# A change to a kernel

A Trainium2 kernel in raw Bass. Each change is traced through the code before it is run; then its result is given, and at the end why.

## The inputs

From the reference program:

~~~python
D_MODEL = 1024
BATCH = 1
SEQ = 256
DEPTH = 1
HEAD_DIM = 128
N_HEADS_MOBA = 8
N_HEADS_GDN = 8
MOBA_WIDTH = N_HEADS_MOBA * HEAD_DIM
GDN_WIDTH = N_HEADS_GDN * HEAD_DIM
MOBA_BLOCK = 256
MOBA_TOPK = 3
MOBA_Q_CHUNK = 32
GDN_CHUNK = 64
CONV_WIDTH = 4
ROPE_THETA = 10000.0
D_FF = -(-8 * D_MODEL // (3 * 256)) * 256
PLE_DIM = 256
EPS = 1e-6
IN_SIZES = (MOBA_WIDTH, MOBA_WIDTH, MOBA_WIDTH, 3 * GDN_WIDTH, GDN_WIDTH,
            N_HEADS_GDN, N_HEADS_GDN, D_MODEL, D_MODEL)
IN_SPLITS = tuple(int(s) for s in np.cumsum(IN_SIZES)[:-1])
IN_WIDTH = int(sum(IN_SIZES))
MEM_LEN = 256
DA_HEADS = 4
DA_QK_DIM = 64
DA_V_DIM = 2 * DA_QK_DIM
DA_WIDTH = DA_HEADS * DA_V_DIM
QK_WIDTH = DA_HEADS * 2 * DA_QK_DIM
POOL_WINDOWS = (2, 4, 8, 16)
POOL_GROUPS = len(POOL_WINDOWS)
POOL_WIDTH = D_MODEL - DA_WIDTH
POOL_GROUP_DIM = POOL_WIDTH // POOL_GROUPS
MIX_WIDTH = DA_WIDTH + POOL_WIDTH
IN_WIDTH_2 = 2 * QK_WIDTH + DA_WIDTH + POOL_WIDTH
ROPE_THETA_2 = 500000.0
def setup_inputs(seed=0):
    out = dict(first_inputs(seed))
    for name, value in second_inputs(seed + 1).items():
        if name != "x":
            out[name + "_2"] = value
    return out
def setup_inputs(seed=0):
    import zlib
    import numpy as np
    out = dict(_drawn_inputs(seed))
    spreads = {}
    factors = {'g_mix_pre_2': 4.329,
     'lambda_q1_2': 8.0,
     'lambda_k1_2': 4.389,
     'lambda_q2_2': 3.741,
     'lambda_k2_2': 2.784,
     'g_subln_2': 8.0,
     'g_mix_post_2': 5.521,
     'g_x_pre_2': 6.352,
     'g_mem_2': 4.304,
     'g_x_post_2': 19.439,
     'g_ffn_pre_2': 12.866,
     'g_ffn_post_2': 31.523}
    for name, (base, spread) in spreads.items():
        noise = np.random.default_rng([zlib.crc32(name.encode()), seed]).standard_normal(out[name].shape)
        drawn = base * np.exp(spread * noise) if base else spread * noise
        out[name] = __import__('jax').numpy.asarray(drawn.astype(out[name].dtype))
    for name, factor in factors.items():
        out[name] = (out[name] * factor).astype(out[name].dtype)
    return out
~~~

## The kernel

This version passes the check below. Parts that the changes do not touch are left out, as marked.

~~~python
from contextlib import ExitStack
import numpy as np
import concourse.bass as bass
from concourse import mybir
F32 = mybir.dt.float32
F32R = mybir.dt.float32r
I32 = mybir.dt.int32
ALU = mybir.AluOpType
ACT = mybir.ActivationFunctionType
AX = mybir.AxisListType
P = 128
SEQ = 256
# ... lines 13 to 16 left out
GH = 4
# ... lines 18 to 24 left out
HALF = P // 2
LAM_INIT = 0.2
WINDOWS = (2, 4, 8, 16)
RAW, SPLIT = 4, 6
# ... lines 29 to 41 left out
    row, col = i[:, None], i[None, :]
# ... lines 43 to 68 left out
    def mark(self, *name):
        self.n += 1
        if name:
            self.names[name] = self.n
        return self.sem, 1
# ... lines 74 to 110 left out
    def columns(m, c0, n=512):
        per = UNIT // n
# ... lines 113 to 139 left out
    for step in SCHEDULE:
        if step in EMBEDDED:
# ... lines 142 to 147 left out
def build(nc, a, out, known):
# ... lines 149 to 154 left out
    for n, (step, j, _) in enumerate(UNITS):
# ... lines 156 to 175 left out
    with ctx:
# ... lines 177 to 179 left out
        at = [base]
# ... lines 181 to 202 left out
        TOKENS = [P, NT, GH, HD]
# ... lines 204 to 207 left out
        C = big("C", 24, [P, 3 * GH, SEQ])
# ... lines 209 to 213 left out
        T = big("T", 60, [P, NT, GH, HALF])
        Td = big("Td", 62, [P, NT, GH, HALF])
        TT = big("TT", 64, TOKENS)
        X = big("X", 68, [P, NT, GH, HALF])
# ... lines 218 to 226 left out
        AT = big("AT", 86, TOKENS)
# ... lines 228 to 231 left out
        S = big("S", 72, [P, GH, HD])
# ... lines 233 to 279 left out
        ident, tri, ones = square(0), square(1), square(2)
# ... lines 281 to 334 left out
        Q = [ctx.enter_context(nc.psum_tensor(f"Q{n}", [P, 512], F32)) for n in range(4)]
        diff_banks = [[Q[0], Q[1], Q[2]], [Q[3], L[0], L[2]]]
        tensor_done, scalar_done, vector_done = sem("tensor_done"), sem("scalar_done"), sem("vector_done")
# ... lines 338 to 340 left out
        PE = Done(tensor_done, known.get("pe"))
        AC = Done(scalar_done, known.get("act"))
# ... lines 343 to 348 left out
        def fed(step, units=None):
# ... lines 350 to 358 left out
        def conv_bank(gr, part, ct):
            if (gr, part) == (0, 0):
                return L[ct][:, 0:SEQ]
            pair = Q[2:4] if (gr, part) == (0, 1) else L[2 * (part % 2):2 * (part % 2) + 2]
            return pair[ct // 2][:, (ct % 2) * SEQ:(ct % 2 + 1) * SEQ]
        @block.sync
        def _(sp):
            for t in range(NT):
                sp.dma_start(x0[:, t, :], a["x"][0][t * P:(t + 1) * P, :]).then_inc(landed[f"x{t}"], 16)
            for n, (step, _, src) in enumerate(UNITS):
                if n >= RAW:
                    sp.wait_ge(w_lo_there, n - RAW + 1)
                dst = raw[:, n % RAW, :].rearrange("p (k n) -> p k n", k=src.shape[1])
                sp.dma_start(dst, src).then_inc(w_landed[n % RAW], 16)
# ... lines 373 to 397 left out
        def _(pe):
            mm, turn = nc.tensor.matmul, nc.tensor.transpose
# ... lines 400 to 431 left out
            def row_piece(step, j, t, c, sH, sL, k_tiles):
# ... lines 433 to 441 left out
                elif j == k_tiles - 1:
                    last.then_inc(*PE.mark(step, "bank", 2 * t + c))
# ... lines 444 to 513 left out
            def skewed_columns(first, second, first_banks, second_banks):
# ... lines 515 to 517 left out
                column_unit(first[0], first[1], first_banks, tiles=(0,))
                turn_half(source, 0, 1)
                column_unit(first[0], first[1] + 1, first_banks, tiles=(0,))
                bank_free(source, 0, 1)
                column_unit(second[0], second[1], second_banks, tiles=(0,))
                wait_low(source, 0, 1)
                for j in range(2, 4):
                    column_unit(first[0], first[1] + j, first_banks, tiles=(0,))
                turn_half(source, 1, 0)
                column_unit(second[0], second[1] + 1, second_banks, tiles=(0,))
                wait_low(source, 1, 0)
                bank_free(source, 1, 0)
                column_unit(first[0], first[1], first_banks, tiles=(1,))
                turn_half(source, 1, 1)
                column_unit(first[0], first[1] + 1, first_banks, tiles=(1,))
                bank_free(source, 1, 1)
                for j in range(2):
                    column_unit(second[0], second[1] + j, second_banks, tiles=(1,), used=0)
                wait_low(source, 1, 1)
                column_unit(first[0], first[1] + 2, first_banks, tiles=(1,))
                column_unit(first[0], first[1] + 3, first_banks, tiles=(1,), used=3)
# ... lines 539 to 564 left out
            def turn_tiles(step, src, tiles, ready):
                for j in tiles:
                    for t in range(NT):
                        pe.wait_ge(*ready(j, t))
                        for i in range(2):
                            last = turn(Q[j][:, i * SEQ + t * P:i * SEQ + (t + 1) * P],
                                        src[:, t, (2 * j + i) * P:(2 * j + i + 1) * P], ident)
                    last.then_inc(*PE.mark(step, "turned", j))
            def turn_half(source, t, half):
# ... lines 574 to 583 left out
                for i in range(4):
                    last = turn(Q[2 * t + half][:, i * P:(i + 1) * P], src[:, t, (4 * half + i) * P:(4 * half + i + 1) * P], ident)
                last.then_inc(*PE.mark(source, "turned", t, half))
            def wait_low(source, t, half):
                pe.wait_ge(*VE(source, "lo", t, half))
            def turn_embedding():
                pe.wait_ge(landed["p"], 16)
                pe.wait_ge(*VE(("mem",), "lo", 3))
                for i in range(2):
                    for t in range(NT):
                        last = turn(Q[3][:, i * SEQ + t * P:i * SEQ + (t + 1) * P], pt[:, t, i * P:(i + 1) * P], ident)
                last.then_inc(*PE.mark(("p",), "turned"))
# ... lines 596 to 606 left out
            def heads2(part):
                for pair in range(2):
                    b = 2 * part + pair
                    for i in range(2):
                        for t in range(NT):
                            hh = 2 * pair + i
                            last = turn(Q[b][:, i * SEQ + t * P:i * SEQ + (t + 1) * P],
                                        qk2[:, t, part, 2 * hh:2 * hh + 2, :].rearrange("p m d -> p (m d)"), ident)
                    last.then_inc(*PE.mark(("heads2",), "turned", b))
            def keys(step, banks, between=None):
                for pair in range(2):
                    if pair and between:
                        between()
                    for k in range(KD):
                        n0 = NUMBER[step, k // 2]
                        if pair == 0 and k % 2 == 0:
                            pe.wait_ge(w_lo_there, n0 + 1)
                        wH, wL = unit(n0, 2)
                        for ct in (pair, pair + 2):
                            bank = banks[ct // 2][:, (ct % 2) * SEQ:(ct % 2 + 1) * SEQ]
                            sH, sL = wH[:, k % 2, ct * P:(ct + 1) * P], wL[:, k % 2, ct * P:(ct + 1) * P]
                            mm(bank, sH, mH[:, k, :], start=k == 0, stop=False)
                            mm(bank, sH, mL[:, k, :], start=False, stop=False)
                            last = mm(bank, sL, mH[:, k, :], start=False, stop=k == KD - 1)
                        if pair == 1 and k % 2 == 1:
                            last.then_inc(w_used, 1)
            def turn_probs(j, bank):
                pe.wait_ge(*VE(("probs",), "probs", min(j, 1), GH - 1))
                for i in range(GH):
                    last = turn(bank[:, i * P:(i + 1) * P], pd[:, i, j * P:(j + 1) * P], ident)
                last.then_inc(*PE.mark(("probs",), "probs turned", j))
# ... lines 638 to 640 left out
            def cross_turn(t):
                for half in range(2):
# ... lines 643 to 645 left out
                    for i in range(4):
                        last = turn(Q[half][:, i * P:(i + 1) * P], cq[:, t, (4 * half + i) * P:(4 * half + i + 1) * P], ident)
                    last.then_inc(*PE.mark(("cross",), "turned", t, half))
            def cross_scores(t):
                step = ("cross",)
                for i in range(GH):
# ... lines 652 to 656 left out
                    bank = L[2 * t + i // 2][:, (i % 2) * SEQ:(i % 2 + 1) * SEQ]
                    for k in range(2):
                        last = mm(bank, cqT[:, 2 * i + k, t * P:(t + 1) * P], xkT[:, 2 * i + k, :], start=k == 0, stop=k == 1)
                    if i % 2:
                        last.then_inc(*PE.mark(step, "scores", t, i // 2))
            def cross_probs(t):
                step = ("cross",)
                for j in range(2):
# ... lines 665 to 667 left out
                    for i in range(GH):
                        last = turn(Q[2 * t + j][:, i * P:(i + 1) * P], cp[:, t, i, j * P:(j + 1) * P], ident)
                    last.then_inc(*PE.mark(step, "probs turned", t, j))
# ... lines 671 to 682 left out
            def conv(gr, part, inside_=None):
# ... lines 684 to 704 left out
                for pair in range(1 if late else 0, 2):
                    for k in range(KD):
                        if pair == 0 and k == 2 and inside_:
                            inside_()
                        if pair == 0 and k % 2 == 0:
                            pe.wait_ge(w_lo_there, n0 + k // 2 + 1)
                        wH, wL = unit(n0 + k // 2, 2)
                        for ct in (pair, pair + 2):
                            bank = conv_bank(gr, part, ct)
                            sH, sL = wH[:, k % 2, ct * P:(ct + 1) * P], wL[:, k % 2, ct * P:(ct + 1) * P]
                            mm(bank, sH, uH[:, k, :], start=k == 0, stop=False)
                            mm(bank, sH, uL[:, k, :], start=False, stop=False)
                            last = mm(bank, sL, uH[:, k, :], start=False, stop=k == KD - 1)
                        if pair == 1 and k % 2 == 1:
# ... lines 719 to 750 left out
            for step in SCHEDULE:
                kind = step[0]
                if kind == "u":
# ... lines 754 to 756 left out
                    pe.wait_ge(landed["ident"], 16)
                    pe.wait_ge(landed["cwr"], 16)
                    pe.wait_ge(landed["ln0"], 16)
                    turn(L[3][:, 0:n], cwr[0:n, :], ident[0:n, 0:n]).then_inc(*PE.mark(step, "taps"))
                    warm(5)
                    for t in range(NT):
                        for j in range(4):
                            pe.wait_ge(*(VE(step, "scaled", 1, j) if t == 1 and j < 2 else AC(step, "scaled", t, j // 2)))
                            for i in range(2):
                                last = turn(Q[j][:, i * SEQ + t * P:i * SEQ + (t + 1) * P], xn0[:, t, (2 * j + i) * P:(2 * j + i + 1) * P], ident)
                            if t == 1:
                                last.then_inc(*PE.mark(step, "turned", j))
                elif step in INSIDE:
                    continue
# ... lines 771 to 777 left out
                elif kind == "rates":
                    pe.wait_ge(*VE(("ba",), "turned"))
                    for t in range(NT):
                        last = turn(Q[1][:, t * 16:t * 16 + 16], baT[0:16, t * P:(t + 1) * P], ident[0:16, 0:16])
# ... lines 782 to 787 left out
                elif kind == "tok":
                    gr = step[1]
                    for part in range(3):
                        for t in range(NT):
# ... lines 792 to 799 left out
                            for i in range(GH):
                                last = turn(Q[b % 3][:, i * P:(i + 1) * P], C[:, part * GH + i, t * P:(t + 1) * P], ident)
                            last.then_inc(*PE.mark(step, "turned", part, t))
# ... lines 803 to 818 left out
                elif kind == "feat":
# ... lines 820 to 825 left out
                    for b, (what, t) in enumerate(lots):
# ... lines 827 to 831 left out
                        for i in range(GH):
                            last = turn(Q[b % 3][:, i * P:(i + 1) * P], src[what](t, i), ident)
                        last.then_inc(*PE.mark(step, "turned", b))
# ... lines 835 to 843 left out
                elif kind == "att":
                    gr = step[1]
                    for b in range(4):
                        part, pair = b // 2, b % 2
                        pe.wait_ge(*VE(("moba", gr, part), "rope", 1))
                        pe.wait_ge(*VE(("feat", gr), "attn", 1, 1))
                        for i in range(2):
                            for t in range(NT):
                                last = turn(Q[b][:, i * SEQ + t * P:i * SEQ + (t + 1) * P], mtok[:, part, t, 2 * pair + i, :], ident)
                        last.then_inc(*PE.mark(step, "turned", b))
# ... lines 854 to 864 left out
                    for b, j in enumerate((0, 1, 2)):
                        if b == 1:
                            fill(step, 3, (0,))
                        pe.wait_ge(*VE(step, "probs", 2 if b else 0))
                        for i in range(GH):
                            last = turn(Q[b][:, i * P:(i + 1) * P], pr[:, i, j * P:(j + 1) * P], ident)
                        last.then_inc(*PE.mark(step, "probs turned", b))
                    fill(step, 3, (1,))
                    pe.wait_ge(*AC(("moba", gr, 2), "v", 1))
                    pe.wait_ge(*AC(step, "probs", 2))
                    for i in range(GH):
                        bank = Q[3 if i < 2 else 0]
                        c0 = (i % 2) * SEQ
                        mm(bank[:, c0:c0 + SEQ], mtok[:, 2, 0, i, :], prT[:, i, 0:SEQ], start=True, stop=False)
                        last = mm(bank[:, c0 + P:c0 + SEQ], mtok[:, 2, 1, i, :], prT[:, i, SEQ:3 * P], start=False, stop=True)
                        if i % 2:
                            last.then_inc(*PE.mark(step, "out", i // 2))
                elif kind in ("proj_b", "w_out", "ple_gate", "xq", "xo"):
                    skewed_rows(step)
                elif kind == "inv":
                    gr = step[1]
                    fill(step, 0)
                    diagonal = [slice(0, HALF), slice(HALF, P)]
                    def tiles(bank, i):
                        return [bank[d, i * HALF:(i + 1) * HALF] for d in diagonal]
                    def turn_blocks(bank, src, t):
                        for i in range(GH):
# ... lines 892 to 897 stand in the diff
                        turn_blocks(Q[t], Td, t).then_inc(*PE.mark(step, "T0", t))
                    fill(step, 1)
                    for l in range(1, LEVELS):
                        A = [Q[2], Q[3], Q[0], Q[1]] if l % 2 else Q
# ... lines 902 to 929 stand in the diff
                    iv = ("inv", gr)
                    fill(iv, LEVELS, (1,))
                    pe.wait_ge(*VE(iv, "TT", LEVELS - 1, 1))
                    for t in range(NT):
                        for i in range(GH):
                            last = mm(Q[t][:, i * P:(i + 1) * P], TT[:, t, i, :], tok[:, t, 2, i, :], start=True, stop=True)
                        last.then_inc(*PE.mark(step, "u", t))
                    for i in range(GH):
                        last = mm(Q[2][:, i * P:(i + 1) * P], kbe[:, i, :], TT[:, 1, i, :], start=True, stop=True)
                    last.then_inc(*PE.mark(step, "wT"))
                    pe.wait_ge(*AC(step, "u", 0))
                    for i in range(GH):
                        last = mm(Q[3][:, i * P:(i + 1) * P], kdec[:, i, :], vn[:, 0, i, :], start=True, stop=True)
                    last.then_inc(*PE.mark(step, "S"))
                    for i in range(GH):
                        last = mm(Q[0][:, i * P:(i + 1) * P], aT[:, 0, i, :], vn[:, 0, i, :], start=True, stop=True)
                    last.then_inc(*PE.mark(step, "o", 0))
                    pe.wait_ge(*AC(step, "S"))
                    for i in range(GH):
                        last = mm(Q[2][:, i * P:(i + 1) * P], wT[:, i, :], S[:, i, :], start=True, stop=True)
# ... lines 950 to 972 left out
                elif kind == "ffn":
# ... lines 974 to 978 left out
                    if c == 0:
                        skewed_columns((step, 0), (step, half), [L[0], L[2]], [L[1], L[3]])
                        continue
                    for j in range(half):
                        column_unit(step, j, [Q[0], Q[1]] if c == 1 else [L[0], L[2]], n)
                    if c > 0:
                        prev = ("ffn", blk, c - 1)
                        pe.wait_ge(*VE(prev, "hidden", 1))
                        for j in range(2):
                            for i in range(2):
                                for t in range(NT):
                                    last = turn(Q[2 * (c % 2) + j][:, i * SEQ + t * P:i * SEQ + (t + 1) * P],
                                                hm[:, t, (2 * j + i) * P:(2 * j + i + 1) * P], ident)
                            last.then_inc(*PE.mark(prev, "turned", j))
                    for j in range(half, 2 * half):
                        column_unit(step, j, [L[1], L[3]] if c < 5 else [Q[1], Q[0]], n)
                elif kind == "down":
# ... lines 996 to 999 left out
                    for k in range(KF - TAIL):
                        if k == 1:
                            pe.wait_ge(*VE(prev, "hidden", 1))
                            for i in range(2):
                                for t in range(NT):
                                    last = turn(Q[0][:, i * SEQ + t * P:i * SEQ + (t + 1) * P], hm[:, t, i * P:(i + 1) * P], ident)
                            last.then_inc(*PE.mark(prev, "turned", 0))
# ... lines 1007 to 1022 left out
                elif kind == "in2":
# ... lines 1024 to 1026 left out
                    elif c == 3:
# ... lines 1028 to 1032 left out
                        turn(Q[3][:, 0:4], psr[:, :], ident[0:4, 0:4]).then_inc(*PE.mark(("pool",), "scale"))
# ... lines 1034 to 1051 left out
                elif kind == "diff":
                    pe.wait_ge(*AC(("heads2",), "heads", 3))
                    banks = diff_banks
                    for i in range(GH):
                        for m in range(2):
                            d = slice(64 * m, 64 * m + 64)
# ... lines 1058 to 1061 left out
                    for i in range(GH):
                        for m in range(2):
                            d = slice(64 * m, 64 * m + 64)
# ... lines 1065 to 1086 left out
                elif kind == "dnorm":
                    for j in range(4):
                        column_unit(("xkv", 2), j, [Q[0], Q[3]], sH=mH, sL=mL)
                    for t in range(NT):
                        pe.wait_ge(*VE(step, "da", t * GH + GH - 1))
                        for i in range(GH):
                            last = turn(Q[1 + t][:, i * P:(i + 1) * P], da[:, t, i, :], ident)
                        last.then_inc(*PE.mark(step, "turned", t))
# ... lines 1095 to 1113 left out
        def _(act):
            made = [0]
            copy, actf = nc.scalar.copy, nc.scalar.activation
            def split_up_to(n):
                while made[0] < min(n, len(UNITS)):
# ... lines 1119 to 1130 left out
                    copy(halves[SLOT[u]][0], raw[:, u % RAW, :]).then_inc(w_hi_there, 1)
                    made[0] += 1
            def hi_wide(step, dst, tiles=range(4)):
                for j in tiles:
                    act.wait_ge(*PE(step, "turned", j))
                    copy(dst[:, 2 * j:2 * j + 2, :], Q[j][:].rearrange("p (k n) -> p k n", k=2)).then_inc(*AC.mark(step, "hi", j))
            def hi_half(step, t, half):
                act.wait_ge(*PE(step, "turned", t, half))
                copy(uH[:, 4 * half:4 * half + 4, t * P:(t + 1) * P], Q[2 * t + half][:].rearrange("p (k n) -> p k n", k=4)).then_inc(*AC.mark(step, "hi", t, half))
# ... lines 1140 to 1143 left out
            def keys_out(c, banks):
                step = ("xkv", c)
                act.wait_ge(*fed(step))
                for b in range(2):
                    copy(xkT[:, 4 * c + 2 * b:4 * c + 2 * b + 2, :], banks[b][:].rearrange("p (k n) -> p k n", k=2)).then_inc(*AC.mark(step, b))
            def values_out(c, banks):
                step = ("xkv", c)
                act.wait_ge(*fed(step))
                for t in range(NT):
                    copy(xv[:, t, (c - 2) * 512:(c - 1) * 512], banks[t][:]).then_inc(*AC.mark(step, t))
            def heads2(part):
                dst = dkT if part else dqT
                for pair in range(2):
                    b = 2 * part + pair
                    act.wait_ge(*PE(("heads2",), "turned", b))
                    actf(dst[:, 2 * pair:2 * pair + 2, :], Q[b][:].rearrange("p (h d) -> p h d", h=2), ACT.Copy,
                         scale=1.0 if part else 0.125).then_inc(*AC.mark(("heads2",), "heads", b))
            def cross_heads(t):
                act.wait_ge(*PE(("cross",), "turned", t, 1))
# ... lines 1163 to 1169 left out
            def cross_probs(t):
                for j in range(2):
                    act.wait_ge(*PE(("cross",), "probs turned", t, j))
                    copy(cpT[:, j, :, t * P:(t + 1) * P], Q[2 * t + j][:].rearrange("p (h d) -> p h d", h=GH)).then_inc(*AC.mark(("cross",), "probs", t, j))
            def cross_hi(t):
                for c in range(2):
                    act.wait_ge(*PE(("cross",), "out", t, c))
                    copy(uH[:, 4 * c:4 * c + 4, t * P:(t + 1) * P], Q[2 * t + c][:].rearrange("p (h d) -> p h d", h=4)).then_inc(*AC.mark(("cross",), "hi", t, c))
            def kept(what, t, c):
                act.wait_ge(*VE(("norm", what), "next", t, c))
                copy(h[:, t, c * 512:(c + 1) * 512], L[2 * t + c][:]).then_inc(*AC.mark(("norm", what), "kept", t, c))
# ... lines 1181 to 1183 left out
            def row_sum(what, b):
                t, c = b // 2, b % 2
                src_step = SOURCE[what]
                act.wait_ge(*(PE(src_step, "bank", b) if b < 3 else fed(src_step)))
                cc = slice(c * 512, (c + 1) * 512)
# ... lines 1189 to 1196 left out
            def load(name, dst, src, *waits, **how):
                for wt in waits:
                    act.wait_ge(*wt)
                act.dma_start(dst, src, **how).then_inc(landed[name], 16)
            def parameters(what):
                done = VE(("norm", what), "next", 1, 1)
                if what == "mix":
# ... lines 1204 to 1207 left out
                    for n, v_ in enumerate(("lambda_q1_2", "lambda_k1_2", "lambda_q2_2", "lambda_k2_2")):
# ... lines 1209 to 1225 left out
            load("ident", table[:, 0:P], a["table"][:, 0:P])
# ... lines 1227 to 1229 left out
            for step in SCHEDULE:
# ... lines 1231 to 1235 left out
                if kind == "u":
# ... lines 1237 to 1243 left out
                    for half in range(2):
                        cc = slice(half * 512, (half + 1) * 512)
# ... lines 1246 to 1249 left out
                    for j in (1, 3):
                        act.wait_ge(*PE(step, "turned", j))
# ... lines 1252 to 1282 left out
                elif kind == "tok":
                    def token_major(part, t):
                        act.wait_ge(*PE(step, "turned", part, t))
                        if part == 0 and t == 0 and step[1] == 1:
                            act.wait_ge(*PE(("scan", 0), "o", 1))
                        copy(tok[:, t, part, :, :], Q[(part * NT + t) % 3][:].rearrange("p (h d) -> p h d", h=GH)).then_inc(*AC.mark(step, "out", part, t))
# ... lines 1289 to 1310 left out
                elif kind == "moba":
                    _, gr, part = step
                    if part == 2:
# ... lines 1314 to 1316 left out
                        for t in range(NT):
                            copy(mtok[:, 2, t, :, :], L[2 + t][:].rearrange("p (h d) -> p h d", h=GH)).then_inc(*AC.mark(step, "v", t))
                elif kind == "feat":
# ... lines 1320 to 1322 left out
                    for b in range(7):
                        if b == 3:
                            fill(step, 1)
                        act.wait_ge(*PE(step, "turned", b))
                        copy(outs[b], Q[b % 3][:].rearrange("p (h d) -> p h d", h=GH)).then_inc(*AC.mark(step, "out", b))
                    fill(step, 2)
                    fill(step, 3)
                elif kind == "att":
                    gr = step[1]
                    outs = [qTa[:, 0:2, :], qTa[:, 2:4, :], kTa[:, 0:2, :], kTa[:, 2:4, :]]
                    for b in range(4):
                        act.wait_ge(*PE(step, "turned", b))
# ... lines 1335 to 1342 left out
                                p_, q_ = pr[:, i, P:3 * P], Q[1 + i // 2][:, (i % 2) * SEQ:(i % 2 + 1) * SEQ]
                            n_ = t * GH + i
                            act.wait_ge(*VE(step, "max", 1 + i // 2 if t else 0))
                            actf(p_, q_, ACT.Exp, bias=nm[:, n_:n_ + 1], accum_out=rs[:, n_:n_ + 1]).then_inc(*AC.mark(step, "exp", t, i))
                    for i in range(1, 4):
                        fill(step, i)
                    for b in range(3):
                        act.wait_ge(*PE(step, "probs turned", b))
                        copy(prT[:, :, b * P:(b + 1) * P], Q[b][:].rearrange("p (h d) -> p h d", h=GH)).then_inc(*AC.mark(step, "probs", b))
                    for b in range(2):
                        act.wait_ge(*PE(step, "out", b))
                        copy(yH[:, gr * GH + 2 * b:gr * GH + 2 * b + 2, :], Q[3 if b == 0 else 0][:].rearrange("p (h d) -> p h d", h=2)).then_inc(*AC.mark(step, "hi", b))
                elif kind in ("z", "ga", "gb"):
                    c = step[1]
                    act.wait_ge(*fed(step))
                    dst = {"z": z, "ga": gs, "gb": gsb}[kind]
                    fn = ACT.Silu if kind == "z" else ACT.Sigmoid
                    banks = {"z": ((0, 1), (2, 3)), "ga": ((0, 1), (0, 1)), "gb": ((2, 3), (0, 1))}[kind][c]
                    for t in range(NT):
                        last = actf(dst[:, t, c * 512:(c + 1) * 512], L[banks[t]][:], fn)
                    last.then_inc(*AC.mark(step))
                elif kind == "inv":
                    fill(step, 0)
                    def blocks(bank):
                        return bank[:, 0:GH * HALF].rearrange("p (h d) -> p h d", h=GH)
                    for t in range(NT):
                        act.wait_ge(*PE(step, "T0", t))
                        copy(T[:, t], blocks(Q[t])).then_inc(*AC.mark(step, "T", 0, t))
                    for l in range(1, LEVELS):
                        fill(step, l)
                        if l > 1:
                            for t in range(NT):
                                act.wait_ge(*PE(step, "turned", l, t))
                                bank = Q[t] if l % 2 else Q[2 + t]
                                if l < LEVELS - 1:
                                    copy(Td[:, t], blocks(bank)).then_inc(*AC.mark(step, "TT", l, t))
                                else:
                                    for d in (slice(0, HALF), slice(HALF, P)):
                                        last = copy(TT[d, t, :, d], blocks(bank)[d])
                                    last.then_inc(*AC.mark(step, "TT", l, t))
                    fill(step, LEVELS)
                elif kind == "scan":
                    for t in range(NT):
                        act.wait_ge(*PE(step, "u", t))
                        copy(vn[:, t], Q[t][:].rearrange("p (h d) -> p h d", h=GH)).then_inc(*AC.mark(step, "u", t))
                    act.wait_ge(*PE(step, "wT"))
                    copy(wT[:], Q[2][:].rearrange("p (h d) -> p h d", h=GH)).then_inc(*AC.mark(step, "wT"))
                    act.wait_ge(*PE(step, "S"))
                    copy(S[:], Q[3][:].rearrange("p (h d) -> p h d", h=GH)).then_inc(*AC.mark(step, "S"))
                    gr = step[1]
                    for t in range(NT):
                        act.wait_ge(*PE(step, "o", t))
                        ot = Q[t][:].rearrange("p (h d) -> p h d", h=GH)
                        actf(sq[t][:], ot, ACT.Square).then_inc(*AC.mark(step, "sq", t))
                    if gr == 1:
                        load("mem", mem[:], tokens(a["mem_2"][0]), PE(("scan", 1), "o", 1), VE(("scan", 1), "sum", 1))
                        load("lnm", lnm[:], a["g_mem_2"].rearrange("(k p) -> p k", p=P), VE(("inv", 1), "TT", LEVELS - 1, 1),
                             allow_slow_non_contiguous=True)
                elif kind == "yb":
                    for i in range(KD):
                        if i >= 4:
                            hi_half(step, (i - 4) // 2, i % 2)
                        fill(step, i)
# ... lines 1406 to 1422 left out
                elif kind == "down":
                    prev = ("ffn", step[1], 5)
                    if step[1] == 1:
# ... lines 1426 to 1428 left out
                        for j in range(4):
                            act.wait_ge(*PE(("mem",), "turned", j))
# ... lines 1431 to 1435 left out
                        act.wait_ge(*PE(("p",), "turned"))
                        copy(pH[:], Q[3][:].rearrange("p (k n) -> p k n", k=2)).then_inc(*AC.mark(("p",), "hi"))
# ... lines 1438 to 1449 left out
                elif kind == "norm":
# ... lines 1451 to 1456 left out
                    if what == "ffn2":
# ... lines 1458 to 1460 left out
                        copy(hg[:, 0, 0:512], L[3][:]).then_inc(*AC.mark(("norm", what), "last"))
                        continue
# ... lines 1463 to 1491 left out
                elif kind == "ffn":
# ... lines 1493 to 1508 left out
                    for c_ in todo:
# ... lines 1510 to 1520 left out
                        for j in range(2 if c_ < 5 else 1):
                            act.wait_ge(*PE(prev, "turned", j))
                            bank = Q[2 * ((c_ + 1) % 2) + j]
                            copy(hH[:, 4 * c_ + 2 * j:4 * c_ + 2 * j + 2, :], bank[:].rearrange("p (k n) -> p k n", k=2)).then_inc(*AC.mark(prev, "hi", j))
                    split_up_to(FREED[consumed - 1] - 1)
                elif kind == "in2":
                    c = step[1]
                    def projected(t):
                        src = L[(0, 1, 1, 0)[c] + 2 * t][:]
                        if c < 2:
                            dst, src = qk2[:, t, c, :, :], src.rearrange("p (h d) -> p h d", h=2 * GH)
                        elif c == 2:
                            dst, src = v2[:, t, :, :], src.rearrange("p (h d) -> p h d", h=GH)
                        else:
                            dst = u2[:, t, :]
                        actf(dst, src, ACT.Copy, scale=rstd_h[:, t:t + 1]).then_inc(*AC.mark(step, t))
                    if c == 0:
                        split_past(step, 1)
                        for t in range(NT):
                            act.wait_ge(*VE(("next", "ple"), "rstd", t))
                            cc = slice(t * ROPE2, (t + 1) * ROPE2)
# ... lines 1542 to 1550 left out
                    else:
                        if c == 2:
                            split_past(step, 1)
                            heads2(1)
                            for b in range(2):
                                act.wait_ge(*PE(("pool",), "pooled", b))
                                copy(poolT[:, 2 * b:2 * b + 2, :], L[2 * b][:].rearrange("p (k n) -> p k n", k=2)).then_inc(*AC.mark(("pool",), "pooled", b))
# ... lines 1558 to 1583 left out
                elif kind == "xkv":
                    c = step[1]
                    if c == 1:
                        for b in range(3):
                            act.wait_ge(*PE(("probs",), "probs turned", b))
                            copy(pdT[:, :, b * P:(b + 1) * P], Q[3 if b == 1 else 0][:].rearrange("p (h d) -> p h d", h=GH)).then_inc(*AC.mark(("probs",), "probs", b))
# ... lines 1590 to 1604 left out
                elif kind == "dnorm":
                    split_past(("xkv", 2), 3)
                    for t in range(NT):
                        act.wait_ge(*PE(step, "turned", t))
                        copy(uH[:, 0:4, t * P:(t + 1) * P], Q[1 + t][:].rearrange("p (k n) -> p k n", k=4)).then_inc(*AC.mark(step, "hi", t))
                    values_out(2, [Q[0], Q[3]])
                    split_freed(("out2",), KD - TAIL - 1)
                elif kind == "xq":
                    split_freed(step, KD - TAIL - 1)
                    def queries(t, c):
                        act.wait_ge(*(PE(step, "bank", 2 * t + c) if 2 * t + c < 3 else fed(step)))
# ... lines 1616 to 1643 left out
        def _(dve):
# ... lines 1645 to 1662 left out
            def rsqrt(dst, src, *name, bank=None):
                n = src.shape[1]
                t_ = rt[:, 0:n]
                y = dst if bank is None else bank[:, 0:n]
                ts(y.bitcast(I32), src.bitcast(I32), -0.5, 1597463007.0, ALU.mult, ALU.add)
                for i in range(3):
                    stt(t_, src, -0.5, y, ALU.mult, ALU.mult)
                    tt(t_, t_, y, ALU.mult)
                    stt(dst if i == 2 else y, t_, 1.5, y, ALU.add, ALU.mult, *(name if i == 2 else ()))
            def rsqrt_one(dst, src, *name):
                y, t_, u_ = dst, rt[:, 0:1], rt[:, 1:2]
# ... lines 1674 to 1684 left out
            def lo_wide(step, dH, dL, tiles=range(4)):
                for j in tiles:
# ... lines 1687 to 1689 left out
            def heads(bank, n=GH):
                return bank[:].rearrange("p (h d) -> p h d", h=n)
# ... lines 1692 to 1714 left out
            def added(what, t, half):
                post, pre = RES[what]
                step = ("norm", what)
                b, cc = 2 * t + half, slice(half * 512, (half + 1) * 512)
# ... lines 1719 to 1727 left out
            def scaled(what, t, half):
                if RES[what][1]:
                    b, cc = 2 * t + half, slice(half * 512, (half + 1) * 512)
# ... lines 1731 to 1736 left out
            def roped(step, t):
                _, gr, part = step
                if t == 0:
                    dve.wait_ge(*fed(step))
                    if gr == 1 and part == 0:
                        dve.wait_ge(*PE(("att", 0), "turned", 3))
# ... lines 1743 to 1754 left out
            for step in SCHEDULE:
                kind = step[0]
                if kind == "u":
# ... lines 1758 to 1766 left out
                    for j in range(2):
                        cc = slice(j * SEQ, (j + 1) * SEQ)
                        vector_next(V.tensor_scalar(xn0[:, 1, cc], x0[:, 1, cc], rstd0[:, 1:2], None, ALU.mult), step, "scaled", 1, j)
                    for j in range(4):
                        if j % 2:
                            dve.wait_ge(*AC(step, "hi", 2 * j + 1))
                        else:
                            dve.wait_ge(*PE(step, "turned", j))
# ... lines 1775 to 1785 left out
                elif kind == "ba":
                    dve.wait_ge(*PE(step))
                    v(V.tensor_copy(baT[0:16, :], Q[0][0:16, 0:SEQ]), step, "turned")
                elif kind == "rates":
                    dve.wait_ge(*PE(step))
                    v(V.tensor_copy(ba, Q[1][:, 0:32]), step, "ba")
                    a_, b_ = Q[1][:, 32:48], Q[2][:, 0:16]
                    av = a_.rearrange("p (t n) -> p t n", t=NT)
# ... lines 1794 to 1804 left out
                elif kind == "conv":
# ... lines 1806 to 1809 left out
                    for ct in range(4):
# ... lines 1811 to 1813 left out
                        dst = C[:, part * GH + ct, :]
# ... lines 1815 to 1871 left out
                elif kind == "within":
# ... lines 1873 to 1875 left out
                    for t in range(NT):
                        dve.wait_ge(*AC(("decay", gr), "decay", t))
                        for pair in range(2):
                            dve.wait_ge(*PE(("feat", gr), "kk", t, pair))
# ... lines 1880 to 1888 left out
                elif kind == "att":
# ... lines 1890 to 1893 left out
                    for pair in range(2):
                        dve.wait_ge(*PE(step, "scores", 1 + pair))
# ... lines 1896 to 1913 left out
                elif kind == "inv":
                    gr = step[1]
                    def blocks(bank):
                        return bank[:, 0:GH * HALF].rearrange("p (h d) -> p h d", h=GH)
# ... lines 1918 to 1920 left out
                    for l in range(1, LEVELS):
                        A = [Q[2], Q[3]] if l % 2 else [Q[0], Q[1]]
                        for t in range(NT):
                            dve.wait_ge(*PE(step, "X", l, t))
# ... lines 1925 to 1927 left out
                                v(V.tensor_copy(X[upper, t], blocks(A[t])[upper]), step, "X", l, t)
# ... lines 1929 to 1951 left out
                elif kind == "proj_a":
                    dve.wait_ge(*AC(("ga", 1)))
                    for t in range(NT):
                        for c in range(2):
                            b = 2 * t + c
                            dve.wait_ge(*(PE(step, "bank", b) if b < 3 else fed(step)))
                            gt = gs[:, t, c * 512:(c + 1) * 512]
                            vector_next(V.tensor_tensor(gt, gt, L[2 * t + c][:], ALU.mult), step, "mul", 2 * t + c)
                elif kind == "proj_b":
                    dve.wait_ge(*AC(("gb", 1)))
                    def merged(t, c):
                        b = 2 * t + c
                        dve.wait_ge(*(PE(("proj_b",), "bank", b) if b < 3 else fed(("proj_b",))))
# ... lines 1965 to 2113 left out
                elif kind == "diff":
                    for m in range(2):
# ... lines 2116 to 2119 left out
                        for pair in range(2):
                            dve.wait_ge(*PE(step, "scores", m, 1 + pair))
# ... lines 2122 to 2151 left out
                elif kind == "cross":
                    def copy_heads(t):
                        dve.wait_ge(*PE(step, "turned", t, 0))
                        ts(cqT[:, 0:4, t * P:(t + 1) * P], heads(Q[0]), 1.0 / 16, None, ALU.mult, None, step, "heads", t)
                    def largest(t):
                        for pair in range(2):
                            dve.wait_ge(*PE(step, "scores", t, pair))
# ... lines 2159 to 2198 left out
~~~

## The check

Each version is built for the chip and then run in the instruction-level simulator with its race detector on. The run must end, and the outputs must be finite and agree with the reference within bounds. A version can fail by a data race, a semaphore race, a deadlock, NaN or inf, wrong values, a read of memory that it has not written, or a refusal by the build. The simulator fills memory that was never written with NaN and refuses most reads of bytes that still belong to an earlier tile. The race detector takes semaphore waits and drains, with what follows from them, as order. Queue order serves between TensorE's matmuls and transposes, except in the row-tile case below; on another engine it does not order a compute instruction's write after an earlier compute instruction's read, whatever the distance. It also counts as data races, when nothing orders them, two engines on one PSUM bank and 32-partition quadrant, reads included; two matmuls from different row tiles of one tiling mode into one bank and quadrant; and two Pool instructions in which different Q7 cores both read or both write the same 16 partitions, the cores being counted from each operand's start partition. A wait on an engine's compute instruction covers its earlier compute instructions. Most reads of SBUF or PSUM bytes last written under another tensor's name are refused, padding included.

## Change 1, to the kernel above

~~~diff
--- before.py
+++ after.py
@@ -892,6 +892,10 @@
                             for b, d in enumerate(diagonal):
                                 last = mm(tiles(bank, i)[b], src[d, t, i, :], ident[d, d], start=True, stop=True)
                         return last
+                    def placed(l):
+                        for i0 in range(0, GH, 2):
+                            for i, b in ((i0, 0), (i0 + 1, 1), (i0, 1), (i0 + 1, 0)):
+                                yield (i, b, b, i) if l == 1 else (i, b, i % 2, i0 + b)
                     pe.wait_ge(*VE(step, "Td"))
                     pe.wait_ge(*VE(("att", gr), "lo", 1))
                     for t in range(NT):
@@ -902,28 +906,37 @@
                         top = l == LEVELS - 1
                         for t in range(NT):
                             pe.wait_ge(*(VE(step, "T", l - 1, t) if l > 1 else AC(step, "T", 0, t)))
-                            for i in range(GH):
-                                for b, d in enumerate(diagonal):
-                                    if top and b == 0:
-                                        continue
-                                    k = diagonal[0] if top else d
-                                    last = mm(tiles(A[t], i)[b], AT[k, t, i, d], T[k, t, i, :], start=True, stop=True)
+                            if top:
+                                for i in range(GH):
+                                    k, d = diagonal
+                                    last = mm(tiles(A[t], i)[1], AT[k, t, i, d], T[k, t, i, :], start=True, stop=True)
+                            else:
+                                for i, b, group, place_ in placed(l):
+                                    d = diagonal[b]
+                                    last = mm(tiles(A[t], place_)[group], AT[d, t, i, d], T[d, t, i, :], start=True, stop=True)
                             last.then_inc(*PE.mark(step, "X", l, t))
                         if l > 1:
                             for t in range(NT):
-                                turn_blocks(A[2 + t], T, t).then_inc(*PE.mark(step, "turned", l, t))
+                                if top:
+                                    last = turn_blocks(A[2 + t], T, t)
+                                else:
+                                    for pair in range(2):
+                                        last = turn(A[2 + t][:, pair * P:(pair + 1) * P],
+                                                    T[:, t, 2 * pair:2 * pair + 2, :].rearrange("p h d -> p (h d)"), ident)
+                                last.then_inc(*PE.mark(step, "turned", l, t))
                         fill(step, l + 1, (0,) if l == LEVELS - 1 else None)
                         for t in range(NT):
                             pe.wait_ge(*VE(step, "X", l, t))
                             if l > 1:
                                 pe.wait_ge(*AC(step, "TT", l, t))
-                            for i in range(GH):
-                                if top:
+                            if top:
+                                for i in range(GH):
                                     d = diagonal[1]
                                     last = mm(tiles(A[t], i)[0], X[d, t, i, :], TT[d, t, i, d], start=True, stop=True)
-                                else:
-                                    for b, d in enumerate(diagonal):
-                                        last = mm(tiles(A[t], i)[b], Td[d, t, i, :], X[d, t, i, :], start=True, stop=True)
+                            else:
+                                for i, b, group, place_ in placed(l):
+                                    d = diagonal[group]
+                                    last = mm(tiles(A[t], i)[b], Td[d, t, place_, :], X[d, t, place_, :], start=True, stop=True)
                             last.then_inc(*PE.mark(step, "Y", l, t))
                 elif kind == "scan":
                     gr = step[1]
~~~

### Trace

1. The diff, hunk by hunk, all inside TensorE's `inv` step.
- Hunk 1 adds `placed(l)`, a generator of `(i, b, group, place_)`.
- Hunk 2a splits the X matmuls. The `top` branch is rewritten. The other levels write `tiles(A[t], place_)[group]` from `AT[d, t, i, d]` and `T[d, t, i, :]`.
- Hunk 2b replaces `turn_blocks` on middle levels by two full 128×128 transposes of `T[:, t, 2*pair:2*pair+2, :]` into `A[2+t]`.
- Hunk 2c splits the Y matmuls. The non-top ones write `tiles(A[t], i)[b]` from `Td[d, t, place_, :]` and `X[d, t, place_, :]` with `d = diagonal[group]`.
- No wait, mark or buffer is added or removed.

2. `placed` run by hand, with GH = 4.
- Issue order of (i, b): (0,0), (1,1), (0,1), (1,0), then (2,0), (3,1), (2,1), (3,0).
- l = 1: group = b and place_ = i. This is the old layout in a new order.
- l > 1, i0 = 0: (0,0) gives group 0, place 0. (1,1) gives group 1, place 1. (0,1) gives group 0, place 1. (1,0) gives group 1, place 0.
- l > 1, i0 = 2: (2,0) gives (0,2). (3,1) gives (1,3). (2,1) gives (0,3). (3,0) gives (1,2).
- The eight (group, place_) pairs are distinct and cover 2 halves × 4 column blocks of 64. Columns 0:256 of the bank are written on all 128 partitions, so `blocks(bank)` reads nothing unwritten.

3. Does the new transpose give the layout that Y reads?
- The input `T[:, t, 2p:2p+2, :]` flattened is [128, 128] fp32. Partition `b*64 + r`, column `h*64 + c` holds block b of head 2p+h. The two heads are adjacent in T's shape [P, NT, GH, HALF], so the merge is contiguous.
- The output partition is `h*64 + c` and the output column is `p*128 + b*64 + r`.
- ScalarE's `copy(Td[:, t], blocks(bank))` therefore puts the transposed block b of head i at partition half i % 2, slot 2p + b = i0 + b. That is exactly (group, place_).
- The old form `mm(tiles(bank, i)[b], src[d, t, i, :], ident[d, d])` gave the same transposed block at (b, i). The values are unchanged and only their position moves.
- Output columns run 0:128 and 128:256, within one bank, with an fp32 source, the same operand kinds as the other `turn` calls with `ident`.

4. Do X and Y agree on the new layout?
- X for (i, b) is `AT[d,t,i,d].T @ T[d,t,i,:]`, as before, now landing at (group, place_).
- Y reads `Td` and `X` at (group, place_), which are the transposed T block and the X block of the same (i, b), and writes to (b, i), the old position. The T update on VectorE sees the old layout.
- At l = 1, `Td` is VectorE's original, which is in the (b, i) layout, and `placed(1)` uses that layout.
- At the top level `k, d = diagonal` gives k = diagonal[0], d = diagonal[1], output index 1. This equals the old loop with b = 0 skipped. The top level keeps `turn_blocks`, so ScalarE's `copy(TT[d, t, :, d], blocks(bank)[d])` reads the old layout.
- VectorE's evacuation of X for non-top levels (lines 1925 to 1927) is left out. If it applies a level mask, the printed lines do not show whether the mask is the same for both halves and all heads.

5. Waits around the moved transposes.
- They read T after `pe.wait_ge(*VE(step, "T", l - 1, t))` for both t, as the old `turn_blocks` did. They write the same banks `A[2 + t]`, and the mark `"turned", l, t` rides on the last transpose.
- The Trainium skill's "TensorE: Matmul & The Clock Gate" page states that matmuls complete in program order, so a mark on `last` covers the earlier ones.
- The number of marks is unchanged, so semaphore values are the same. No semaphore race or deadlock arises.
- Every matmul has `start=True, stop=True`. Clearing the written-bits harms no open group.

6. PE tile position of each matmul. The row tile comes from the operands' start partition and the column tile from the output's start partition.
- Old code: operands at `diagonal[b]`, output at `diagonal[b]`. Row tile 0 wrote quadrants 0–1 only and row tile 64 wrote quadrants 2–3 only. Across the X loop or the Y loop of a non-top level, no quadrant was written from two row tiles.
- The old top level had X from row 0 into quadrants 2–3 and Y from row 64 into quadrants 0–1. These are different quadrants, and a VectorE wait stands between them.
- New l = 1: group = b, so the same holds and no conflict exists.

7. New X loop at l = 2, t = 0. Here A = Q and the bank is Q[0].
- mm1 (0,0): row tile 0, output partitions 0:64, columns 0:64.
- mm2 (1,1): row tile 64, partitions 64:128, columns 64:128.
- mm3 (0,1): row tile 64, partitions 0:64, columns 64:128.
- mm4 (1,0): row tile 0, partitions 64:128, columns 0:64.
- Question: do two row tiles write one bank and quadrant? mm1 (row 0) and mm3 (row 64) both write quadrants 0–1 of Q[0]. mm2 (row 64) and mm4 (row 0) both write quadrants 2–3. All four are 64×64 tiles, one tiling mode.
- Does anything order them? The loop body is a bare `mm`. The only wait precedes mm1, and `then_inc` comes after the eighth matmul. There is no drain and no self-wait.
- The interleaved order keeps neighbours on different quadrants, but mm2 between mm1 and mm3 is only queue order, which the check does not accept across row tiles. Disjoint columns do not help, since the rule goes by bank and quadrant.
- The Trainium skill's "PSUM — Partial Sum Buffer" page states that different row tiles cannot use one bank at the same time, that software must synchronise them, and that such writes raise the collision error.
- This is a bank conflict on every schedule, provided a level with 1 < l < LEVELS − 1 exists. LEVELS is left out. ScalarE's branch `if l < LEVELS - 1` under `if l > 1` and `fill(step, l + 1, ...)` point to several levels.

8. New Y loop at l = 2. The row tile is `group` and the output half is `b`. (0,0) is row 0 into partitions 0:64. (1,0) is row 64 into partitions 0:64. (1,1) is row 64 and (0,1) is row 0, both into 64:128. The same conflict recurs in Q[t], again with no wait inside the loop. Every later middle level repeats it, with Q[2], Q[3] on odd levels.

9. Operand legality. Off-diagonal tiles such as row 64 with column 0 already occur in the top level, and `lhsT` and `rhs` share their start partition in each new `mm`. Starts of 0 and 64 are valid tile positions. A build refusal is not indicated.

10. Weighing. The layout change is arithmetically consistent (steps 3 and 4), and the waits are intact. The certain fault is the unordered pair mm1 and mm3 from row tiles 0 and 64 into quadrants 0–1 of Q[0], at l = 2 of the first `inv` step. A mask mismatch in the left-out VectorE lines is only possible and would surface later, at the comparison. The forecast is a data race of the PSUM bank kind.

Verdict before the run: it fails with a data race (chance of passing: 10 in 100).

### Result

The version failed with a data race.

~~~text
PsumBankConflict: PSUM bank conflict (core 0): PE WRITE(Q0) and the earlier PE WRITE(Q0) both use PSUM bank 4, partitions 0-31, and nothing orders them: the earlier instruction is PE instruction #736 and engine PE is only synchronized with PE instructions through #727. PSUM collision: two Tensor Engine matmuls from different row tiles (stationary operands at SBUF partitions 0 and 64, tiling mode 64x64) write the same PSUM bank quadrant (partitions 0-63 and 0-63) without ordering. The PE array runs different row tiles of one tiling mode concurrently; on trn2 this is NRT error 1004 (PSUM_COLLISION) at 4 or more fp32 columns per matmul and silently wrong sums at 1-2 columns.
Prior Instruction I-2501 :  PE Matmult wait:S[vector_done]>=174 out=[dt.float32@Q0_set:[[512, 64], [1, 64]]] in=[dt.float32@T_70_set:[[512, 64], [1, 64]], dt.float32@AT_83_set:[[1024, 64], [1, 64]]] start_tensor_calc=True stop_tensor_calc=True tile_size=(64, 64) tile_position=(0, 0) 
Current Instruction I-2503 :  PE Matmult out=[dt.float32@Q0_set+64:[[512, 64], [1, 64]]] in=[dt.float32@T_70_set+32768:[[512, 64], [1, 64]], dt.float32@AT_83_set+65600:[[1024, 64], [1, 64]]] start_tensor_calc=True stop_tensor_calc=True tile_size=(64, 64) tile_position=(64, 0) 
~~~

## Trying a fix

Step 7 found it: I-2501 and I-2503 are its mm1 (row tile 0) and mm3 (row tile 64), both into partitions 0-63 of Q0; step 8 names the Y twin. The same-half matmuls must finish before the crossing ones, so a TensorE self-wait separates the two sets.

~~~diff
--- before.py
+++ after.py
@@ -894,7 +894,8 @@
                         return last
                     def placed(l):
-                        for i0 in range(0, GH, 2):
-                            for i, b in ((i0, 0), (i0 + 1, 1), (i0, 1), (i0 + 1, 0)):
-                                yield (i, b, b, i) if l == 1 else (i, b, i % 2, i0 + b)
+                        for cross in range(2):
+                            for i in range(GH):
+                                b = (i + cross) % 2
+                                yield (i, b, b, i) if l == 1 else (i, b, i % 2, i - i % 2 + b)
                     pe.wait_ge(*VE(step, "Td"))
                     pe.wait_ge(*VE(("att", gr), "lo", 1))
@@ -912,5 +913,8 @@
                                     last = mm(tiles(A[t], i)[1], AT[k, t, i, d], T[k, t, i, :], start=True, stop=True)
                             else:
-                                for i, b, group, place_ in placed(l):
+                                for nth, (i, b, group, place_) in enumerate(placed(l)):
+                                    if l > 1 and nth == GH:
+                                        last.then_inc(*PE.mark(step, "X same half", l, t))
+                                        pe.wait_ge(*PE(step, "X same half", l, t))
                                     d = diagonal[b]
                                     last = mm(tiles(A[t], place_)[group], AT[d, t, i, d], T[d, t, i, :], start=True, stop=True)
@@ -935,5 +939,8 @@
                                     last = mm(tiles(A[t], i)[0], X[d, t, i, :], TT[d, t, i, d], start=True, stop=True)
                             else:
-                                for i, b, group, place_ in placed(l):
+                                for nth, (i, b, group, place_) in enumerate(placed(l)):
+                                    if l > 1 and nth == GH:
+                                        last.then_inc(*PE.mark(step, "Y same half", l, t))
+                                        pe.wait_ge(*PE(step, "Y same half", l, t))
                                     d = diagonal[group]
                                     last = mm(tiles(A[t], i)[b], Td[d, t, place_, :], X[d, t, place_, :], start=True, stop=True)
~~~

The first four matmuls keep row tile and output half equal; the last four cross, after a wait on the fourth. No quadrant then sees two unordered row tiles, in X or Y. The wait follows its own increment, so it cannot deadlock. The added marks shift later counts, which named lookups likely absorb. The left-out VectorE evacuation of X remains the main risk to the values. Chance of passing: 86 in 100.

The patched version passed the check.

The run confirms that self-waits at `nth == GH` in X and Y order the two row tiles within the check; the patched version was not run on a chip. It cures the fault. The full transposes and the placed layout stay; overlap between same-half and crossing matmuls is given up. The waits were not run separately. That named lookups absorb the added marks was guessed from left-out lines, and the pass bears it out. No other printed place needs mending.

## Why change 1 failed

The rule comes from the Trainium skill's "PSUM — Partial Sum Buffer" page: different row tiles of one tiling mode writing one bank and quadrant need software ordering, and disjoint columns do not help. Before the change, operands and output of a middle level shared the same `d`, so each row tile owned its quadrants. With 64 fp32 columns per matmul, the message and that page both give error 1004 on a chip; this kernel was not run there.

The trace in hindsight. Step 7 decided it. It rested on the left-out `LEVELS`; the message settles that a middle level writing `Q0` exists. Step 4's open doubt about a mask in VectorE's left-out evacuation of X is answered as far as the check goes: the patched version keeps the new X layout and its outputs agree with the reference. Step 8's conflict in the Y loop follows from the code but was never reported, since the first run stopped in X and the patched version orders both loops. Step 9 is confirmed, as the kernel built.

To carry over. When a change moves the operand or output partitions of row-tiled matmuls, list row tile, bank and quadrant for every matmul between two waits. Writes from two row tiles of one tiling mode into one bank and quadrant conflict unless something orders them, such as a wait on the earlier one's completion. Disjoint columns or another matmul issued between them do not order them.
